# A change to a kernel

A Trainium2 kernel in Tile. Each change is traced through the code before it is run; then its result is given, and at the end why.

## The inputs

From the reference program:

~~~python
D_MODEL = 1024
BATCH = 1
SEQ = 1024
DEPTH = 2
N_META = 16
N_EVEN = (DEPTH + 1) // 2
N_ODD = DEPTH // 2
LRU_WIDTH = D_MODEL // 2
LRU_HEADS = 4
LRU_HEAD_DIM = LRU_WIDTH // LRU_HEADS
CONV_WIDTH = 4
LRU_C = 8.0
MLA_HEADS = 8
MLA_NOPE = 64
MLA_ROPE = 32
MLA_V = 64
MLA_Q_RANK = D_MODEL // 4
MLA_KV_RANK = D_MODEL // 8
ATTN_BLOCK = 128
EVEN_IN = 2 * LRU_WIDTH + MLA_Q_RANK + MLA_KV_RANK + MLA_ROPE
EVEN_MIX = LRU_WIDTH + MLA_HEADS * MLA_V
RET_HEADS = 4
RET_QK_DIM = D_MODEL // RET_HEADS
RET_V_DIM = 2 * RET_QK_DIM
RET_CHUNK = 128
RET_IN = 2 * RET_HEADS * RET_QK_DIM + 2 * RET_HEADS * RET_V_DIM
RET_MIX = RET_HEADS * RET_V_DIM
D_FF = 4 * D_MODEL
ROPE_BASE = 10000.0
DN_ALPHA = (2 * DEPTH) ** 0.25
DN_BETA = (8 * DEPTH) ** -0.25
EPS = 1e-5
NEG_INF = -1e30
kernel_name = 'hybrid_rglru_mla_retention_deepnorm'
_drawn_inputs = setup_inputs
def setup_inputs(seed: int = 0) -> dict:
    key = jax.random.key(seed)
    ks = iter(jax.random.split(key, 40))
    f32 = jnp.float32
    def nrm(shape, scale):
        return jax.random.normal(next(ks), shape, f32) * scale
    u = jax.random.uniform(next(ks), (N_EVEN, LRU_WIDTH), f32, minval=0.9, maxval=0.999)
    a_base = u ** (1.0 / LRU_C)
    lru_lambda = jnp.log(a_base) - jnp.log1p(-a_base)
    return {
        'x': nrm((BATCH, SEQ, D_MODEL), 1.0),
        'meta_tokens': nrm((N_META, D_MODEL), 1.0),
        'ev_w_in': nrm((N_EVEN, D_MODEL, EVEN_IN), D_MODEL ** -0.5),
        'ev_conv_w': nrm((N_EVEN, CONV_WIDTH, LRU_WIDTH), CONV_WIDTH ** -0.5),
        'ev_conv_b': nrm((N_EVEN, LRU_WIDTH), 0.02),
        'ev_w_rg_a': nrm((N_EVEN, LRU_HEADS, LRU_HEAD_DIM, LRU_HEAD_DIM), LRU_HEAD_DIM ** -0.5),
        'ev_b_rg_a': nrm((N_EVEN, LRU_WIDTH), 0.02),
        'ev_w_rg_x': nrm((N_EVEN, LRU_HEADS, LRU_HEAD_DIM, LRU_HEAD_DIM), LRU_HEAD_DIM ** -0.5),
        'ev_b_rg_x': nrm((N_EVEN, LRU_WIDTH), 0.02),
        'ev_lru_lambda': lru_lambda,
        'ev_q_norm_g': 1.0 + nrm((N_EVEN, MLA_Q_RANK), 0.02),
        'ev_w_uq': nrm((N_EVEN, MLA_Q_RANK, MLA_HEADS * (MLA_NOPE + MLA_ROPE)), MLA_Q_RANK ** -0.5),
        'ev_kv_norm_g': 1.0 + nrm((N_EVEN, MLA_KV_RANK), 0.02),
        'ev_w_ukv': nrm((N_EVEN, MLA_KV_RANK, MLA_HEADS * (MLA_NOPE + MLA_V)), MLA_KV_RANK ** -0.5),
        'ev_w_out': nrm((N_EVEN, EVEN_MIX, D_MODEL), DN_BETA * EVEN_MIX ** -0.5),
        'od_w_in': nrm((N_ODD, D_MODEL, RET_IN), D_MODEL ** -0.5),
        'od_w_out': nrm((N_ODD, RET_MIX, D_MODEL), DN_BETA * RET_MIX ** -0.5),
        'ln_mix_g': 1.0 + nrm((DEPTH, D_MODEL), 0.02),
        'ln_mix_b': nrm((DEPTH, D_MODEL), 0.02),
        'mlp_w1': nrm((DEPTH, D_MODEL, D_FF), D_MODEL ** -0.5),
        'mlp_w2': nrm((DEPTH, D_FF, D_MODEL), DN_BETA * D_FF ** -0.5),
        'ln_mlp_g': 1.0 + nrm((DEPTH, D_MODEL), 0.02),
        'ln_mlp_b': nrm((DEPTH, D_MODEL), 0.02),
    }
def setup_inputs(seed=0):
    import zlib
    import numpy as np
    out = dict(_drawn_inputs(seed))
    spreads = {}
    factors = {'ev_conv_b': 23.232,
     'ev_b_rg_a': 200.0,
     'ev_b_rg_x': 200.0,
     'ev_q_norm_g': 8.0,
     'ev_kv_norm_g': 8.0,
     'ev_w_rg_a': 30.456,
     'ev_lru_lambda': 23.488,
     'ev_conv_w': 8.0,
     'ev_w_rg_x': 8.0}
    for name, (base, spread) in spreads.items():
        noise = np.random.default_rng([zlib.crc32(name.encode()), seed]).standard_normal(out[name].shape)
        drawn = base * np.exp(spread * noise) if base else spread * noise
        out[name] = __import__('jax').numpy.asarray(drawn.astype(out[name].dtype))
    for name, factor in factors.items():
        out[name] = (out[name] * factor).astype(out[name].dtype)
    return out
~~~

## The kernel

This version passes the check below. Parts that the changes do not touch are left out, as marked.

~~~python
import math
from collections import deque
import numpy as np
import concourse.bass as bass
import concourse.tile as tile
from concourse import mybir
F32 = mybir.dt.float32
F32R = mybir.dt.float32r
AF = mybir.ActivationFunctionType
ALU = mybir.AluOpType
AX = mybir.AxisListType
P = 128
D = 1024
KT = D // P
META = 16
SEQ = 1024
T = META + SEQ
LRU = 512
HEADS = 8
RET = 4
FF = 4096
NB = FF // 512
ALPHA = 4.0 ** 0.25
EPS = 1e-5
SCALE = 96.0 ** -0.5
SLOT = T
NSLOT = 50
SPANS = [(0, 348), (348, 694), (694, 1040)]
HALVES = [(0, 512), (512, 1024)]
CHUNKS = [(0, 272), (272, 528), (528, 784), (784, 1040)]
CHUNKS_X = [(0, 256), (256, 512), (512, 768), (768, 1024)]
ATOK = [(128 * i, min(128 * i + 128, T)) for i in range(9)]
PARAMS = [
    ("cw", 16), ("cb", 4), ("ba", 4), ("bx", 4), ("lam", 4), ("qg", 2), ("kg", 1),
    ("g00", 8), ("b00", 8), ("g01", 8), ("b01", 8), ("g10", 8), ("b10", 8), ("g11", 8), ("b11", 8),
]
CONSTS = [("ident", 128), ("ones", 128), ("amask", 128), ("rmask", 128), ("ks", 36), ("eps", 1)]
def _offsets(fields):
    at, out = 0, {}
    for name, n in fields:
        out[name] = (at, n)
        at += n
    return out, at
def _mtiles(w):
    k, m = w.shape
    return np.ascontiguousarray(
        w.reshape(k // P, P, m // P, P).transpose(2, 1, 0, 3).reshape(m // P, P, k))
def _cols(v):
    return v.reshape(-1, P).T
def _rope_tables(half):
    inv = (10000.0 ** (-np.arange(half, dtype=np.float32) / np.float32(half)).astype(np.float64)).astype(np.float32)
    ang = (np.arange(T, dtype=np.float32)[:, None] * inv[None, :]).astype(np.float64)
    return np.cos(ang).astype(np.float32).T, np.sin(ang).astype(np.float32).T
def _shape_constants():
# ... lines 55 to 57 left out
    def put(name, v):
        a, n = off[name]
        c[:, a:a + n] = v
    idx = np.arange(P)
    put("ident", np.eye(P, dtype=np.float32))
    put("ones", 1.0 / D)
    put("amask", np.where(idx[None, :] <= idx[:, None], 0.0, -1e30))
    put("rmask", np.where(idx[None, :] >= idx[:, None], 1.0, 0.0))
    put("eps", EPS)
    lg = np.log((1.0 - 2.0 ** (-5.0 - np.arange(RET))).astype(np.float32)).astype(np.float64)
    ks = np.zeros((P, RET, 9))
    for j, (a, b) in enumerate(ATOK):
        ks[:b - a, :, j] = np.exp(-lg[None, :] * np.arange(a, b)[:, None]) / 16.0
    put("ks", ks.reshape(P, 36))
    out["consts"] = c
    co, si = _rope_tables(16)
    out["rope32"] = np.stack([np.tile(np.concatenate([co, co]), (4, 1)),
                              np.tile(np.concatenate([-si, si]), (4, 1))])
    co, si = _rope_tables(128)
    out["ropek"] = np.stack([co, si])
    g = np.exp(lg[:, None] * np.arange(META, T)[None, :])
    q = np.stack([co[:, META:], si[:, META:]]).astype(np.float64)
    out["ropeq"] = (q[None] * g[:, None, None, :]).astype(np.float32)
    return {k: np.ascontiguousarray(v, np.float32) for k, v in out.items()}
def _lay_out(inp):
    a = {}
    h = np.concatenate([inp["meta_tokens"], inp["x"][0]], axis=0)
    a["xT"] = h.reshape(T, KT, P).transpose(1, 2, 0)
    w = inp["ev_w_in"][0]
    a["win"] = _mtiles(w[:, :1408])
# ... lines 88 to 116 left out
    return {k: np.ascontiguousarray(v) for k, v in a.items()}
class _Slot:
    def __init__(self, t, i):
        self.t, self.i = t, i
    def __getitem__(self, key):
        return self.t[key]
    @property
    def f(self):
        return self.t.bitcast(F32)
class _Trunk:
    def __init__(self, tc, d, out, scratch, spill):
        self.tc, self.nc, self.d, self.out, self.scratch, self.spill = tc, tc.nc, d, out, scratch, spill
        self.n = 0
    def run(self):
        tc = self.tc
        with tc.tile_pool(name="const", bufs=1) as cp, tc.tile_pool(name="slots", bufs=1) as sp, \
                tc.tile_pool(name="psum", bufs=1, space=bass.MemoryType.PSUM) as pp:
            self.cp, self.sp, self.pp = cp, sp, pp
            self.free = deque(range(NSLOT))
            self.rr = {}
            self.plan()
            self.constants()
            x = self.load_x()
            y, acc = self.even_mixer(x)
            x, acc = self.mlp(0, y, acc, T, SPANS, CHUNKS, keep=False)
            x, acc = self.odd_mixer(x)
            self.mlp(1, x, acc, SEQ, HALVES, CHUNKS_X, keep=False, last=True)
    def name(self, s):
        self.n += 1
        return f"{s}_{self.n}"
    def slot(self, dt=F32, shape=(P, SLOT), rows=P):
        i = self.free.popleft()
        return _Slot(self.sp.tile(list(shape), dt, name=self.name("s"), tag=f"u{i}"), i)
    def drop(self, *slots):
        for s in slots:
            self.free.append(s.i)
    def bank(self, cls):
        i = self.rr.get(cls, 0)
        self.rr[cls] = i + 1
        tag = {"a": ("s0", "s1"), "b": ("s2", "s3"), "t": ("t0", "t1"),
               "all": ("s0", "s1", "s2", "s3")}[cls]
        tag = tag[i % len(tag)]
        shape = [P, 2, 512] if tag[0] == "t" else [P, 512]
        return self.pp.tile(shape, F32, name=self.name("p"), tag=tag)
    def plan(self):
        d = self.d
        u = []
        u += [d["win"][m] for m in (8, 9, 10)] + [d["wkpe"]]
        u += [d["win"][m] for m in (4, 5, 6, 7, 0)] + [d["wrg"]]
        u += [d["win"][m] for m in (1, 2, 3)] + [d["wuqp"], d["wuqn"], d["wukv"]]
        u += [d["wout0"][m] for m in range(8)]
        def mlp(l):
            w1 = [[d[f"w1_{l}"][4 * b + i] for i in range(4)] for b in range(NB)]
            w2 = [[d[f"w2_{l}"][4 * b + i] for i in range(4)] for b in range(NB)]
            o = list(w1[0])
            for b in range(NB):
                if b + 1 < NB:
                    o += w1[b + 1]
                o += w2[b]
            return o
        u += mlp(0)
        for h in range(RET):
            u += [d["wv1"][4 * h + i] for i in range(4)]
            u += [d["wk1"][2 * h + i] for i in range(2)]
            u += [d["wq1"][2 * h + i] for i in range(2)]
            u += [d["wg1"][4 * h + i] for i in range(4)]
        u += [d["wo1a"][m] for m in range(8)]
        u += [d["wo1b"][m] for m in range(8)]
        u += mlp(1)
        self.units = u
        self.raw, self.ready = {}, {}
        self.n_raw = self.n_ready = self.n_used = 0
    def _load(self):
        i = self.n_raw
        src = self.units[i]
        s = self.slot(F32, (P, 1024))
        n = src.shape[-1]
        self.nc.sync.dma_start(s[:, :n], src)
        self.raw[i] = (s, n)
        self.n_raw += 1
    def _split(self):
        i = self.n_ready
        s, n = self.raw.pop(i)
        hi, lo = self.slot(F32R, (P, 1024)), self.slot(F32R, (P, 1024))
        self.round(hi[:, :n], s[:, :n])
        self.nc.vector.tensor_sub(lo[:, :n], s[:, :n], hi.f[:, :n])
        self.drop(s)
        self.ready[i] = (hi, lo)
        self.n_ready += 1
    def round(self, out, in_):
        self.nc.scalar.copy(out, in_)
    def ahead(self, reserve, splits=3, raws=2):
        end = len(self.units)
        while self.n_ready < min(end, self.n_used + splits):
            need = 2 + (1 if self.n_raw <= self.n_ready else 0)
            if len(self.free) < need + reserve:
                break
            if self.n_raw <= self.n_ready:
                self._load()
            self._split()
        while self.n_raw < min(end, self.n_ready + raws) and len(self.free) > reserve:
            self._load()
    def weight(self, reserve=4, splits=2, raws=2):
        i = self.n_used
        if self.n_raw <= i:
            self._load()
        if self.n_ready <= i:
            self._split()
        self.n_used += 1
        self.ahead(reserve, splits, raws)
        return self.ready.pop(i)
    def mm3(self, ps, pairs):
        n = len(pairs)
        for i, ((wh, wl), (xh, xl)) in enumerate(pairs):
            self.nc.tensor.matmul(ps, wh, xh, start=(i == 0), stop=False)
            self.nc.tensor.matmul(ps, wh, xl, start=False, stop=False)
            self.nc.tensor.matmul(ps, wl, xh, start=False, stop=(i == n - 1))
    def gemm(self, ps, w, x, lo, hi, kts=None, k0=0):
        kts = range(len(x)) if kts is None else kts
        self.mm3(ps, [((w[0][:, (k0 + k) * P:(k0 + k + 1) * P], w[1][:, (k0 + k) * P:(k0 + k + 1) * P]),
                       (x[k][0][:, lo:hi], x[k][1][:, lo:hi])) for k in kts])
    def split(self, src, hi, lo, hif, lo_eng=None):
        self.round(hi, src)
        (lo_eng or self.nc.vector).tensor_sub(lo, src, hif)
    def constants(self):
        nc, d = self.nc, self.d
        for key, fields in (("params", PARAMS), ("consts", CONSTS)):
            off, n = _offsets(fields)
            t = self.cp.tile([P, n], F32, name=key)
            nc.gpsimd.dma_start(t, d[key])
            for name, (a, w) in off.items():
                setattr(self, name, t[:, a:a + w])
    def load_x(self):
# ... lines 250 to 252 left out
        for k in range(KT):
            raw, hi, lo = self.slot(), self.slot(F32R), self.slot(F32R)
            (nc.sync if k % 2 else nc.scalar).dma_start(raw[:, :], self.d["xT"][k])
            if k == 1:
                self._split()
# ... lines 258 to 265 left out
    def rstd(self, ps, scale, y, t, v):
        nc = self.nc
        nc.scalar.activation(y, ps, AF.Abs_reciprocal_sqrt, scale=scale, bias=self.eps)
        nc.vector.tensor_scalar(v, ps, -0.5 * scale, -0.5 * EPS, ALU.mult, ALU.add)
        nc.vector.tensor_mul(t, y, y)
        nc.vector.tensor_mul(t, t, v)
        nc.vector.scalar_tensor_tensor(y, t, 1.5, y, ALU.add, ALU.mult)
        return y
    def layer_norm(self, acc, lo, hi, g, b, x, keep, out=None):
        nc = self.nc
        w = hi - lo
        cols = slice(lo, hi)
        tmp, tmp2 = self.slot(), self.slot()
        s1 = tmp[:, 0:w]
# ... lines 280 to 284 left out
        nc.tensor.matmul(mean, self.ones, s1, start=True, stop=True)
# ... lines 286 to 312 left out
    def rows_of(self, x, func=AF.Copy, reserve=6):
        nc = self.nc
        w = self.weight(reserve=reserve)
        t = self.slot()
        for lo, hi in SPANS:
            ps = self.bank("all")[:, :hi - lo]
            self.gemm(ps, w, x, lo, hi)
            nc.scalar.activation(t[:, lo:hi], ps, func)
        self.drop(*w)
        return t
    def rope_tables(self):
        cs, sn = self.slot(), self.slot()
        self.nc.sync.dma_start(cs[:, :], self.d["rope32"][0])
        self.nc.sync.dma_start(sn[:, :], self.d["rope32"][1])
        return cs, sn
    def even_mixer(self, x):
# ... lines 329 to 333 left out
        kp, kph, kpl = self.slot(), self.slot(F32R), self.slot(F32R)
        for lo, hi in SPANS:
# ... lines 336 to 346 left out
        kn = self.latents(lat[2:], self.kg, 8.0)
# ... lines 348 to 386 left out
        for m in range(4):
# ... lines 388 to 393 left out
            nc.vector.tensor_tensor_scan(u[:, :], a[:, :], i[:, :], 0.0, ALU.mult, ALU.add)
            nc.gpsimd.tensor_mul(gate[m][:, :], gate[m][:, :], u[:, :])
            nc.sync.dma_start(self.spill[m], gate[m][:, :])
            self.drop(u, r, a, i, gate[m])
        y = self.attention(q, kn[0], kph, kpl)
        self.ahead(reserve=20)
        out = []
        for m in range(4):
            t = self.slot()
            nc.sync.dma_start(t[:, :], self.spill[m])
            h, l = self.slot(F32R), self.slot(F32R)
            self.split(t[:, :], h[:, :], l[:, :], h.f)
            self.drop(t)
            out.append((h, l))
        return self.out_proj(out + y)
    def softplus8(self):
        nc = self.nc
        t = self.cp.tile([P, 28], F32, name="sp")
        e, s, q, r, m, a, b = (t[:, 4 * i:4 * i + 4] for i in range(7))
        nc.scalar.activation(e, self.lam, AF.Abs)
        nc.scalar.activation(e, e, AF.Exp, scale=-1.0)
        nc.vector.tensor_scalar(s, e, 2.0, None, ALU.add)
        nc.vector.reciprocal(s, s)
        nc.vector.tensor_mul(s, s, e)
        nc.vector.tensor_mul(q, s, s)
        nc.vector.memset(r, 1.0 / 17)
        for n in (15, 13, 11, 9, 7, 5, 3, 1):
            nc.vector.tensor_mul(r, r, q)
            nc.vector.tensor_scalar(r, r, 1.0 / n, None, ALU.add)
        nc.vector.tensor_mul(r, r, s)
        nc.vector.tensor_scalar(m, self.lam, -1.0, 0.0, ALU.mult, ALU.max)
        nc.vector.tensor_scalar(r, r, 2.0, None, ALU.mult)
        nc.vector.tensor_add(m, m, r)
        nc.vector.tensor_scalar(a, m, 8.0, None, ALU.mult)
        nc.vector.tensor_scalar(b, m, -8.0, None, ALU.mult)
        return a, b
    def latents(self, lat, g, scale):
# ... lines 431 to 437 left out
        for lo, hi in SPANS:
            ps = self.bank("all")[:, :hi - lo]
            nc.tensor.matmul(ps, self.ones, s[:, lo:hi], start=True, stop=True)
            r = self.rstd(ps, scale, u[:, 0:hi - lo], u[:, 348:348 + hi - lo], s[:, lo:hi])
            for i, t in enumerate(lat):
                nc.vector.scalar_tensor_tensor(t[:, lo:hi], t[:, lo:hi], g[:, i:i + 1], r, ALU.mult, ALU.mult)
                h, l = out[i]
# ... lines 445 to 447 left out
    def queries(self, qn):
# ... lines 449 to 452 left out
        for j in range(2):
            f, h, l = self.slot(), self.slot(F32R), self.slot(F32R)
            for lo, hi in SPANS:
                t = self.bank("t")
                for n in range(2):
                    ps = t[:, n, :hi - lo]
# ... lines 459 to 462 left out
            nc.vector.tensor_add(f[:, :], f[:, :], h.f)
            nc.scalar.copy(h[:, :], f[:, :])
            nc.vector.tensor_sub(l[:, :], f[:, :], h.f)
            self.drop(f)
            pe.append((h, l))
        self.drop(*w, cs, sn)
        w = self.weight(reserve=12, splits=1, raws=0)
        q = []
        for g in range(4):
            ab = [(self.slot(F32R), self.slot(F32R)) for _ in range(2)]
            for lo, hi in SPANS:
                ps = self.bank("all")[:, :hi - lo]
                self.mm3(ps, [((w[0][:, 512 * k + 128 * g:][:, :P], w[1][:, 512 * k + 128 * g:][:, :P]),
                               (qn[k][0][:, lo:hi], qn[k][1][:, lo:hi])) for k in range(2)])
                self.nope(ps, ab, lo, hi)
            for e in range(2):
                j = (2 * g + e) % 4
                for n in range(2):
                    nc.gpsimd.dma_start(ab[e][n][64:96, :], pe[g // 2][n][32 * j:32 * j + 32, :])
            q += ab
        self.drop(*w)
        for t in pe + qn:
            self.drop(*t)
        return q
    def keys(self, kn, w, g, kph, kpl):
        ab = [(self.slot(F32R), self.slot(F32R)) for _ in range(2)]
        for e in range(2):
            for n, t in enumerate((kph, kpl)):
                self.nc.gpsimd.dma_start(ab[e][n][64:96, :], t[64:96, :])
        for lo, hi in SPANS:
            ps = self.bank("a")[:, :hi - lo]
            self.mm3(ps, [((w[0][:, 128 * g:128 * g + P], w[1][:, 128 * g:128 * g + P]),
                           (kn[0][:, lo:hi], kn[1][:, lo:hi]))])
            self.nope(ps, ab, lo, hi)
        return ab
    def attention(self, q, kn, kph, kpl):
        w = self.weight(reserve=50)
        ks, vs, y, todo = {}, {}, [], []
        ks[0] = self.keys(kn, w, 0, kph, kpl)
        vs[0] = self.values(kn, w, 0)
        for g in range(4):
            down, up = list(range(8, -1, -1)), list(range(9))
            for a, b in zip(down, up):
                todo += [(g, 0, a), (g, 1, b)]
        n = len(todo)
        p, pt, ops, left = {}, {}, {}, {}
        for g in range(4):
            for e in range(2):
                left[g, e] = [4, 4, 1]
        for t in range(-3, n):
            if 0 <= t + 3 < n:
                g, e, i = todo[t + 3]
                if g % 2 == 0 and g // 2 not in vs:
                    vs[g // 2] = self.values(kn, w, g // 2)
                if g not in ks:
                    ks[g] = self.keys(kn, w, g, kph, kpl)
                p[t + 3] = self.softmax(q[2 * g + e], ks[g][e], i)
            if 0 <= t + 1 < n:
                g, e, i = todo[t + 1]
                pt[t + 1] = self.turn(p.pop(t + 1), i)
            if t < 0:
                continue
            g, e, i = todo[t]
            if e == 0 and i == 8:
                y.append((self.slot(F32R), self.slot(F32R)))
            c = i // 4
            if (g, e, c) not in ops:
                ops[g, e, c] = self.bank("b")
            self.weigh(ops[g, e, c], pt.pop(t), vs[g // 2], (2 * g + e) % 4, i)
            left[g, e][c] -= 1
            if left[g, e][c] == 0:
                self.gather(ops.pop((g, e, c)), c, e, *y[g])
            if t % 18 == 17:
                for s in q[2 * g:2 * g + 2] + ks.pop(g):
                    self.drop(*s)
                if g % 2 == 1:
                    self.drop(*vs[g // 2])
        self.drop(*w, *kn, kph, kpl)
        return y
    def nope(self, ps, ab, lo, hi):
        nc = self.nc
        for e, rows in enumerate((slice(0, 64), slice(64, 128))):
            h, l = ab[e]
            nc.scalar.copy(h[0:64, lo:hi], ps[rows])
            nc.vector.tensor_sub(l[0:64, lo:hi], ps[rows], h.f[0:64, lo:hi])
    def values(self, kn, w, half):
        nc = self.nc
        v = [self.slot(F32R, (P, 4, 256)) for _ in range(5)]
        for i, (lo, hi) in enumerate(ATOK):
            n = hi - lo
            ps = self.bank("b")[:n, :256]
            c = slice(512 + 256 * half, 768 + 256 * half)
            self.mm3(ps, [((kn[0][:, lo:hi], kn[1][:, lo:hi]), (w[0][:, c], w[1][:, c]))])
            a, al = self.vtile(v, i)
            nc.scalar.copy(a[:n], ps)
            nc.vector.tensor_sub(al[:n], ps, a.bitcast(F32)[:n])
        return v
    def vtile(self, v, i):
        if i == 8:
            return v[4][:, 0, :], v[4][:, 1, :]
        return v[i // 4][:, i % 4, :], v[2 + i // 4][:, i % 4, :]
    def softmax(self, q, k, i):
        nc = self.nc
        rows = slice(0, 96)
        qa, nk = ATOK[i]
        r = nk - qa
        t = self.bank("t")
        if nk <= 512:
            parts = [(t[:r, 0, :nk], 0, nk)]
            views = [(t[:r, 0, :nk], 0, nk)]
        elif nk <= 1024:
            h = nk // 2
            parts = [(t[:r, 0, :h], 0, h), (t[:r, 1, :h], h, nk)]
            views = [(t[:r, :, :h], 0, nk)]
        else:
            e = self.bank("a")
            parts = [(t[:r, 0, :], 0, 512), (t[:r, 1, :], 512, 1024), (e[:r, :nk - 1024], 1024, nk)]
            views = [(t[:r, :, :], 0, 1024), (e[:r, :nk - 1024], 1024, nk)]
        for ps, a, b in parts:
            self.mm3(ps, [((q[0][rows, qa:nk], q[1][rows, qa:nk]), (k[0][rows, a:b], k[1][rows, a:b]))])
        ps, a, b = parts[-1]
        dg = ps[:, qa - a:nk - a]
        nc.vector.tensor_add(dg, dg, self.amask[:r, :r])
        p = self.slot()
        st = self.slot_small()
        mx, nb, ls, ri = (st[:r, n:n + 1] for n in range(4))
        for n, (vw, a, b) in enumerate(views):
            o = mx if n == 0 else nb
            nc.vector.reduce_max(o, vw, axis=AX.XY if len(vw.shape) == 3 else AX.X)
        if len(views) == 2:
            nc.vector.tensor_max(mx, mx, nb)
        nc.vector.tensor_scalar(nb, mx, -SCALE, None, ALU.mult)
        for n, (vw, a, b) in enumerate(views):
            o = p[:r, a:b]
            if len(vw.shape) == 3:
                o = o.rearrange("p (h n) -> p h n", h=2)
            nc.scalar.activation(o, vw, AF.Exp, scale=SCALE, bias=nb, accum_out=ls if n == 0 else mx)
        if len(views) == 2:
            nc.vector.tensor_add(ls, ls, mx)
        nc.vector.reciprocal(ri, ls)
        nc.gpsimd.tensor_scalar(p[:r, :nk], p[:r, :nk], ri, 1.0, ALU.mult, ALU.mult)
        return p
    def turn(self, p, i):
        nc = self.nc
        r = ATOK[i][1] - ATOK[i][0]
        kts = ATOK[:i + 1]
        out = []
        for c in range(0, len(kts), 4):
            grp = kts[c:c + 4]
            tp = self.bank("a").rearrange("p (j n) -> p j n", j=4)
            pt = self.slot(F32R, (P, 2, 4, 128))
            for j, (a, b) in enumerate(grp):
                nc.tensor.transpose(tp[:b - a, j, :r], p[:r, a:b], self.ident[:r, :r])
            n, m = grp[0][1] - grp[0][0], len(grp)
            nc.scalar.copy(pt[:n, 0, :m, :r], tp[:n, :m, :r])
            nc.vector.tensor_sub(pt[:n, 1, :m, :r], tp[:n, :m, :r], pt.f[:n, 0, :m, :r])
            out.append(pt)
        self.drop(p)
        return out
    def weigh(self, ops, pts, v, hv, i):
        nc = self.nc
        r = ATOK[i][1] - ATOK[i][0]
        oc = ops[:64, 128 * (i % 4):128 * (i % 4) + r]
        cc = slice(64 * hv, 64 * hv + 64)
        for j, (a, b) in enumerate(ATOK[:i + 1]):
            n = b - a
            vh, vl = self.vtile(v, j)
            pt = pts[j // 4]
            ph, pl = pt[:n, 0, j % 4, :r], pt[:n, 1, j % 4, :r]
            nc.tensor.matmul(oc, vh[:n, cc], ph, start=(j == 0), stop=False)
            nc.tensor.matmul(oc, vh[:n, cc], pl, start=False, stop=False)
            nc.tensor.matmul(oc, vl[:n, cc], ph, start=False, stop=(j == i))
        self.drop(*pts)
    def gather(self, ops, c, odd, yh, yl):
        nc = self.nc
        rows = slice(64, 128) if odd else slice(0, 64)
        a = 512 * c
        b = min(a + 512, T)
        nc.scalar.copy(yh[rows, a:b], ops[:64, :b - a])
        nc.vector.tensor_sub(yl[rows, a:b], ops[:64, :b - a], yh.f[rows, a:b])
    def slot_small(self):
        i = self.rr.get("small", 0)
        self.rr["small"] = i + 1
        return self.cp.tile([P, 4], F32, name=self.name("st"), tag=f"st{i % 6}")
    def out_proj(self, y):
        nc = self.nc
        acc = [self.slot() for _ in range(KT)]
        for m in range(KT):
            nc.gpsimd.dma_start(acc[m][:, :], self.d["xT"][m])
        ws = [self.weight(reserve=6, splits=8 - m) for m in range(KT)]
        for lo, hi in CHUNKS:
            for m in range(KT):
                ps = self.bank("b")[:, :hi - lo]
                self.gemm(ps, ws[m], y, lo, hi)
                nc.vector.scalar_tensor_tensor(acc[m][:, lo:hi], acc[m][:, lo:hi], ALPHA, ps, ALU.mult, ALU.add)
            if hi == T:
                for w in ws:
                    self.drop(*w)
            self.layer_norm(acc, lo, hi, self.g00, self.b00, y, True)
        return y, acc
    def mlp(self, l, x, acc, tt, spans, chunks, keep, last=False):
        nc = self.nc
        g, b_ = (self.g01, self.b01) if l == 0 else (self.g11, self.b11)
        def up(ps, r, h, lo, hi):
            nc.scalar.activation(r[:, lo:hi], ps, AF.Relu)
            nc.vector.tensor_mul(r[:, lo:hi], r[:, lo:hi], r[:, lo:hi])
            nc.scalar.copy(h[0][:, lo:hi], r[:, lo:hi])
            nc.vector.tensor_sub(h[1][:, lo:hi], r[:, lo:hi], h[0].f[:, lo:hi])
        def first_block(n):
            ws = [self.weight(reserve=4, splits=n - i) for i in range(n)]
            hs = [(self.slot(F32R), self.slot(F32R)) for _ in range(n)]
            rs = [self.slot() for _ in range(n)]
            for lo, hi in chunks:
                for i in range(n):
                    ps = self.bank("a")[:, :hi - lo]
                    self.gemm(ps, ws[i], x, lo, hi)
                    up(ps, rs[i], hs[i], lo, hi)
            for i in range(n):
                self.drop(*ws[i], rs[i])
            return hs
        def up_block(b):
            hs = first_block(3) if b == 0 else []
            for m in range(len(hs), 4):
                w = self.weight(reserve=3)
                h, r = (self.slot(F32R), self.slot(F32R)), self.slot()
                for lo, hi in spans:
                    ps = self.bank("a")[:, :hi - lo]
                    self.gemm(ps, w, x, lo, hi)
                    up(ps, r, h, lo, hi)
                self.drop(*w, r)
                hs.append(h)
            return hs
        def down(ps, m, lo, hi):
            nc.vector.tensor_add(acc[m][:, lo:hi], acc[m][:, lo:hi], ps)
        h = up_block(0)
        for b in range(NB):
            nxt = up_block(b + 1) if b + 1 < NB else None
            if b + 1 < NB:
                for m in range(0, KT, 2):
                    w = self.weight(reserve=3)
                    for j in range(2):
                        for lo, hi in spans:
                            ps = self.bank("b")[:, :hi - lo]
                            self.gemm(ps, w, h, lo, hi, k0=4 * j)
                            down(ps, m + j, lo, hi)
                    self.drop(*w)
            else:
                ws = [self.weight(reserve=4, splits=6 - m) for m in range(4)]
                for lo, hi in chunks:
                    for m in range(KT):
                        ps = self.bank("b")[:, :hi - lo]
                        self.gemm(ps, ws[m // 2], h, lo, hi, k0=4 * (m % 2))
                        down(ps, m, lo, hi)
                    if hi == tt:
                        for t in ws + h:
                            self.drop(*t)
                    self.layer_norm(acc, lo, hi, g, b_, x, keep, self.out if last else None)
            if b + 1 < NB:
                for t in h:
                    self.drop(*t)
            h = nxt
        if keep:
            return x, acc
        self.drop(*acc)
        return x, None
    def odd_mixer(self, x):
        nc, d = self.nc, self.d
        ck, sk = self.slot(), self.slot()
        nc.sync.dma_start(ck[:, :], d["ropek"][0])
        nc.sync.dma_start(sk[:, :], d["ropek"][1])
        kept = None
        for h in range(RET):
            v = self.ret_values(x)
            k = self.ret_rope(x, SPANS, 0, T, ck, sk)
            cq, sq = self.slot(F32, (P, SEQ)), self.slot(F32, (P, SEQ))
            nc.sync.dma_start(cq[:, :], d["ropeq"][h, 0])
            nc.sync.dma_start(sq[:, :], d["ropeq"][h, 1])
            q = self.ret_rope(x, HALVES, META, SEQ, cq, sq)
            self.drop(cq, sq)
# ... lines 742 to 765 left out
        acc = []
# ... lines 767 to 785 left out
        for lo, hi in CHUNKS_X:
# ... lines 787 to 795 left out
    def reload(self, h):
        out = []
        for m in range(4):
            t = (self.slot(F32R, (P, SEQ)), self.slot(F32R, (P, SEQ)))
            for n in range(2):
                self.nc.gpsimd.dma_start(t[n][:, :], self.scratch[4 * h + m, n])
            out.append(t)
        return out
# ... lines 804 to 807 left out
        for i, (lo, hi) in enumerate(ATOK):
# ... lines 809 to 818 left out
    def rtile(self, v, i):
        if i == 8:
            return v[8][:, 0, :], v[8][:, 1, :]
        return v[i // 2][:, i % 2, :], v[4 + i // 2][:, i % 2, :]
    def ret_rope(self, x, spans, off, n, cs, sn):
# ... lines 824 to 826 left out
        for lo, hi in spans:
            c = hi - lo
            t = self.bank("t")
            for j in range(2):
                self.gemm(t[:, j, :c], w[j], x, off + lo, off + hi)
# ... lines 832 to 837 left out
            nc.vector.tensor_add(b[:, 0, :c], b[:, 0, :c], a[:, 1, :c])
            for j, s in enumerate((a, b)):
                oh, ol = out[j]
                self.split(s[:, 0, :c], oh[:, lo:hi], ol[:, lo:hi], oh.f[:, lo:hi])
# ... lines 842 to 845 left out
    def retain(self, h, q, k, v):
        nc = self.nc
        o = [self.slot(F32, (P, SEQ)) for _ in range(4)]
        for half in range(2):
            base = 512 * half
            end = META + base + 512
            ops = [self.bank("t") for _ in range(2)]
            tiles = [(a, min(b, end)) for a, b in ATOK if a < end]
            def scores(j):
                a, b = tiles[j]
                r = b - a
                at = a - META - base
                lo = max(0, at)
                n = 512 - lo
                ps = self.bank("a")[:r, :n]
                self.mm3(ps, [((k[e][0][:, a:b], k[e][1][:, a:b]),
                               (q[e][0][:, base + lo:base + 512], q[e][1][:, base + lo:base + 512])) for e in range(2)])
                s = self.slot(F32R, (P, 2, 512))
                ks = self.ks[:r, 9 * h + j:9 * h + j + 1]
                m0 = lo - at
                d0 = max(0, r - m0)
                if d0:
                    f = self.slot(F32, (P, 128))
                    nc.vector.scalar_tensor_tensor(f[:r, :d0], ps[:, :d0], ks, self.rmask[:r, m0:r], ALU.mult, ALU.mult)
                    self.split(f[:r, :d0], s[:r, 0, :d0], s[:r, 1, :d0], s.f[:r, 0, :d0])
                    self.drop(f)
                if d0 < n:
                    nc.scalar.activation(s[:r, 0, d0:n], ps[:, d0:], AF.Copy, scale=ks)
                    nc.vector.scalar_tensor_tensor(s[:r, 1, d0:n], ps[:, d0:], ks, s.f[:r, 0, d0:n], ALU.mult, ALU.subtract)
                return s, r, lo, n
            cur = scores(0)
            for j in range(len(tiles)):
                nxt = scores(j + 1) if j + 1 < len(tiles) else None
                s, r, lo, n = cur
                vh, vl = self.rtile(v, j)
                for m in range(4):
                    ps = ops[m // 2][:, m % 2, lo:512]
                    c = slice(128 * m, 128 * m + 128)
                    nc.tensor.matmul(ps, vh[:r, c], s[:r, 0, :n], start=(j == 0), stop=False)
                    nc.tensor.matmul(ps, vh[:r, c], s[:r, 1, :n], start=False, stop=False)
                    nc.tensor.matmul(ps, vl[:r, c], s[:r, 0, :n], start=False, stop=(j == len(tiles) - 1))
                self.drop(s)
                cur = nxt
            for m in range(4):
                src, dst = ops[m // 2][:, m % 2, :], o[m][:, base:base + 512]
                if m % 2:
                    nc.vector.tensor_copy(dst, src)
                else:
                    nc.scalar.copy(dst, src)
        a, u, tmp = self.slot(F32, (P, SEQ)), self.slot(F32, (P, SEQ)), self.slot(F32, (P, SEQ))
        nc.scalar.activation(a[:, :], o[0][:, :], AF.Square)
# ... lines 897 to 899 left out
        nc.scalar.activation(tmp[:, :], o[3][:, :], AF.Square)
        nc.gpsimd.tensor_add(u[:, :], u[:, :], tmp[:, :])
        nc.vector.tensor_add(a[:, :], a[:, :], u[:, :])
        ps = self.bank("t")
        for lo, hi in HALVES:
            c = slice(lo, hi)
            nc.tensor.matmul(ps[:, lo // 512, :], self.ones, a[:, c], start=True, stop=True)
            r = self.rstd(ps[:, lo // 512, :], 2.0, u[:, c], tmp[:, c], a[:, c])
            for m in range(4):
                nc.vector.tensor_mul(o[m][:, c], o[m][:, c], r)
        self.drop(a, u, tmp)
        return o
def _build(nc, arrays):
    d = {}
    for name, a in arrays.items():
        d[name] = nc.dram_tensor(f"in_{name}", a.shape, F32, kind="ExternalInput").ap()
    out = nc.dram_tensor("out_0", (KT, P, SEQ), F32, kind="ExternalOutput").ap()
    scratch = nc.dram_tensor("y_scratch", (12, 2, P, SEQ), F32R, kind="Internal").ap()
    spill = nc.dram_tensor("r_scratch", (4, P, T), F32, kind="Internal").ap()
    with tile.TileContext(nc) as tc:
        _Trunk(tc, d, out, scratch, spill).run()
def kernel(**inputs):
    import concourse.bacc as bacc
    from concourse.bass_utils import run_bass_kernel_spmd
    arrays = _lay_out({k: np.asarray(v) for k, v in inputs.items()})
    arrays.update(_shape_constants())
    nc = bacc.Bacc("TRN2", target_bir_lowering=False, num_devices=1)
    _build(nc, arrays)
    r = run_bass_kernel_spmd(nc, [{f"in_{k}": v for k, v in arrays.items()}], core_ids=[0])
    y = r.results[0]["out_0"]
    return np.ascontiguousarray(y.transpose(2, 0, 1)).reshape(1, SEQ, D)
~~~

## The check

Each version is built for the chip and then run in the instruction-level simulator with its race detector on. The run must end, and the outputs must be finite and agree with the reference within bounds. A version can fail by a data race, a semaphore race, a deadlock, NaN or inf, wrong values, a read of memory that it has not written, or a refusal by the build. The simulator fills memory that was never written with NaN and refuses most reads of bytes that still belong to an earlier tile. Tile gives a tile its slot at its first write; tiles of one tag take their slots in the order in which the code first writes them, while other ready work may be reordered; a deadlock over slots is found when the kernel is built.

## Change 1, to the kernel above

~~~diff
--- before.py
+++ after.py
@@ -29,6 +29,9 @@
 HALVES = [(0, 512), (512, 1024)]
 CHUNKS = [(0, 272), (272, 528), (528, 784), (784, 1040)]
 CHUNKS_X = [(0, 256), (256, 512), (512, 768), (768, 1024)]
+LEAD = 4
+QT = 116
+QTOK = [(QT * i, min(QT * i + QT, T)) for i in range(9)]
 ATOK = [(128 * i, min(128 * i + 128, T)) for i in range(9)]
 PARAMS = [
     ("cw", 16), ("cb", 4), ("ba", 4), ("bx", 4), ("lam", 4), ("qg", 2), ("kg", 1),
@@ -133,6 +136,7 @@
                 tc.tile_pool(name="psum", bufs=1, space=bass.MemoryType.PSUM) as pp:
             self.cp, self.sp, self.pp = cp, sp, pp
             self.free = deque(range(NSLOT))
+            self.rings = [sp.ring(4 * SLOT, name=f"u{i}") for i in range(NSLOT)]
             self.rr = {}
             self.plan()
             self.constants()
@@ -146,7 +150,7 @@
         return f"{s}_{self.n}"
     def slot(self, dt=F32, shape=(P, SLOT), rows=P):
         i = self.free.popleft()
-        return _Slot(self.sp.tile(list(shape), dt, name=self.name("s"), tag=f"u{i}"), i)
+        return _Slot(self.rings[i].tile(list(shape), dt, name=self.name("s")), i)
     def drop(self, *slots):
         for s in slots:
             self.free.append(s.i)
@@ -154,7 +158,7 @@
         i = self.rr.get(cls, 0)
         self.rr[cls] = i + 1
         tag = {"a": ("s0", "s1"), "b": ("s2", "s3"), "t": ("t0", "t1"),
-               "all": ("s0", "s1", "s2", "s3")}[cls]
+               "all": ("s0", "s1", "s2", "s3"), "r": ("s0", "s1"), "c": ("s2",), "o": ("s3",)}[cls]
         tag = tag[i % len(tag)]
         shape = [P, 2, 512] if tag[0] == "t" else [P, 512]
         return self.pp.tile(shape, F32, name=self.name("p"), tag=tag)
@@ -484,60 +488,65 @@
         for t in pe + qn:
             self.drop(*t)
         return q
-    def keys(self, kn, w, g, kph, kpl):
+    def key_tiles(self, kph, kpl):
         ab = [(self.slot(F32R), self.slot(F32R)) for _ in range(2)]
         for e in range(2):
             for n, t in enumerate((kph, kpl)):
                 self.nc.gpsimd.dma_start(ab[e][n][64:96, :], t[64:96, :])
+        return ab
+    def keys(self, kn, w, g, ab):
         for lo, hi in SPANS:
-            ps = self.bank("a")[:, :hi - lo]
+            ps = self.bank("r")[:, :hi - lo]
             self.mm3(ps, [((w[0][:, 128 * g:128 * g + P], w[1][:, 128 * g:128 * g + P]),
                            (kn[0][:, lo:hi], kn[1][:, lo:hi]))])
             self.nope(ps, ab, lo, hi)
         return ab
     def attention(self, q, kn, kph, kpl):
         w = self.weight(reserve=50)
+        kb = [self.key_tiles(kph, kpl) for _ in range(2)]
+        self.drop(kph, kpl)
         ks, vs, y, todo = {}, {}, [], []
-        ks[0] = self.keys(kn, w, 0, kph, kpl)
+        ks[0] = self.keys(kn, w, 0, kb[0])
         vs[0] = self.values(kn, w, 0)
         for g in range(4):
-            down, up = list(range(8, -1, -1)), list(range(9))
-            for a, b in zip(down, up):
-                todo += [(g, 0, a), (g, 1, b)]
+            for a in range(9):
+                todo += [(g, 0, 8 - a), (g, 1, a)]
         n = len(todo)
-        p, pt, ops, left = {}, {}, {}, {}
-        for g in range(4):
-            for e in range(2):
-                left[g, e] = [4, 4, 1]
-        for t in range(-3, n):
-            if 0 <= t + 3 < n:
-                g, e, i = todo[t + 3]
-                if g % 2 == 0 and g // 2 not in vs:
+        sc, p, pt, acc = {}, {}, {}, None
+        L = LEAD
+        for t in range(-L, n):
+            if 0 <= t + L < n:
+                g, e, i = todo[t + L]
+                if g not in ks:
+                    ks[g] = self.keys(kn, w, g, kb[g % 2])
+                if g // 2 not in vs:
                     vs[g // 2] = self.values(kn, w, g // 2)
-                if g not in ks:
-                    ks[g] = self.keys(kn, w, g, kph, kpl)
-                p[t + 3] = self.softmax(q[2 * g + e], ks[g][e], i)
+                sc = self.scores(q[2 * g + e], ks[g][e], i)
             if 0 <= t + 1 < n:
-                g, e, i = todo[t + 1]
-                pt[t + 1] = self.turn(p.pop(t + 1), i)
+                pt[t + 1] = self.turn(p.pop(t + 1), todo[t + 1][2])
+            if 0 <= t + L < n:
+                p[t + L] = self.softmax(sc, todo[t + L][2])
             if t < 0:
                 continue
             g, e, i = todo[t]
-            if e == 0 and i == 8:
+            if t % 18 == 0:
                 y.append((self.slot(F32R), self.slot(F32R)))
-            c = i // 4
-            if (g, e, c) not in ops:
-                ops[g, e, c] = self.bank("b")
-            self.weigh(ops[g, e, c], pt.pop(t), vs[g // 2], (2 * g + e) % 4, i)
-            left[g, e][c] -= 1
-            if left[g, e][c] == 0:
-                self.gather(ops.pop((g, e, c)), c, e, *y[g])
+                acc = self.bank("o")
+            r = QTOK[i][1] - QTOK[i][0]
+            oc = acc[:64, 256 * e + 128 * (t // 2 % 2):][:, :r]
+            self.weigh(oc, pt.pop(t), vs[g // 2], (2 * g + e) % 4, i)
+            self.gather(oc, i, e, *y[g])
             if t % 18 == 17:
-                for s in q[2 * g:2 * g + 2] + ks.pop(g):
+                for s in q[2 * g:2 * g + 2]:
                     self.drop(*s)
+                if g == 2:
+                    for s in ks[1]:
+                        self.drop(*s)
                 if g % 2 == 1:
                     self.drop(*vs[g // 2])
-        self.drop(*w, *kn, kph, kpl)
+        for s in ks[2]:
+            self.drop(*s)
+        self.drop(*w, *kn)
         return y
     def nope(self, ps, ab, lo, hi):
         nc = self.nc
@@ -548,9 +557,9 @@
     def values(self, kn, w, half):
         nc = self.nc
         v = [self.slot(F32R, (P, 4, 256)) for _ in range(5)]
-        for i, (lo, hi) in enumerate(ATOK):
+        for i, (lo, hi) in enumerate(QTOK):
             n = hi - lo
-            ps = self.bank("b")[:n, :256]
+            ps = self.bank("r")[:n, :256]
             c = slice(512 + 256 * half, 768 + 256 * half)
             self.mm3(ps, [((kn[0][:, lo:hi], kn[1][:, lo:hi]), (w[0][:, c], w[1][:, c]))])
             a, al = self.vtile(v, i)
@@ -561,25 +570,32 @@
         if i == 8:
             return v[4][:, 0, :], v[4][:, 1, :]
         return v[i // 4][:, i % 4, :], v[2 + i // 4][:, i % 4, :]
-    def softmax(self, q, k, i):
-        nc = self.nc
+    def scores(self, q, k, i):
         rows = slice(0, 96)
-        qa, nk = ATOK[i]
+        qa, nk = QTOK[i]
         r = nk - qa
-        t = self.bank("t")
         if nk <= 512:
-            parts = [(t[:r, 0, :nk], 0, nk)]
-            views = [(t[:r, 0, :nk], 0, nk)]
+            t = self.bank("c")
+            parts = views = [(t[:r, :nk], 0, nk)]
         elif nk <= 1024:
+            t = self.bank("t")
             h = nk // 2
             parts = [(t[:r, 0, :h], 0, h), (t[:r, 1, :h], h, nk)]
             views = [(t[:r, :, :h], 0, nk)]
         else:
-            e = self.bank("a")
-            parts = [(t[:r, 0, :], 0, 512), (t[:r, 1, :], 512, 1024), (e[:r, :nk - 1024], 1024, nk)]
-            views = [(t[:r, :, :], 0, 1024), (e[:r, :nk - 1024], 1024, nk)]
+            t = self.bank("t")
+            e = self.bank("c")
+            h = qa // 2
+            parts = [(t[:r, 0, :h], 0, h), (t[:r, 1, :h], h, qa), (e[:r, :r], qa, nk)]
+            views = [(t[:r, :, :h], 0, qa), (e[:r, :r], qa, nk)]
         for ps, a, b in parts:
             self.mm3(ps, [((q[0][rows, qa:nk], q[1][rows, qa:nk]), (k[0][rows, a:b], k[1][rows, a:b]))])
+        return parts, views
+    def softmax(self, sc, i):
+        nc = self.nc
+        parts, views = sc
+        qa, nk = QTOK[i]
+        r = nk - qa
         ps, a, b = parts[-1]
         dg = ps[:, qa - a:nk - a]
         nc.vector.tensor_add(dg, dg, self.amask[:r, :r])
@@ -604,42 +620,47 @@
         return p
     def turn(self, p, i):
         nc = self.nc
-        r = ATOK[i][1] - ATOK[i][0]
-        kts = ATOK[:i + 1]
+        r = QTOK[i][1] - QTOK[i][0]
+        kts = QTOK[:i + 1]
         out = []
-        for c in range(0, len(kts), 4):
-            grp = kts[c:c + 4]
-            tp = self.bank("a").rearrange("p (j n) -> p j n", j=4)
+        g = -(-len(kts) // (-(-len(kts) // 4)))
+        for c in range(0, len(kts), g):
+            grp = kts[c:c + g]
+            tp = self.bank("r").rearrange("p (j n) -> p j n", j=4)
             pt = self.slot(F32R, (P, 2, 4, 128))
             for j, (a, b) in enumerate(grp):
                 nc.tensor.transpose(tp[:b - a, j, :r], p[:r, a:b], self.ident[:r, :r])
+                out.append((pt, j))
             n, m = grp[0][1] - grp[0][0], len(grp)
-            nc.scalar.copy(pt[:n, 0, :m, :r], tp[:n, :m, :r])
-            nc.vector.tensor_sub(pt[:n, 1, :m, :r], tp[:n, :m, :r], pt.f[:n, 0, :m, :r])
-            out.append(pt)
+            full = [j for j, (a, b) in enumerate(grp) if b - a == n]
+            for j0, j1, n in [(0, len(full), n)] + [(j, j + 1, b - a) for j, (a, b) in enumerate(grp) if b - a < n]:
+                nc.scalar.copy(pt[:n, 0, j0:j1, :r], tp[:n, j0:j1, :r])
+                nc.vector.tensor_sub(pt[:n, 1, j0:j1, :r], tp[:n, j0:j1, :r], pt.f[:n, 0, j0:j1, :r])
         self.drop(p)
         return out
-    def weigh(self, ops, pts, v, hv, i):
-        nc = self.nc
-        r = ATOK[i][1] - ATOK[i][0]
-        oc = ops[:64, 128 * (i % 4):128 * (i % 4) + r]
+    def weigh(self, oc, pts, v, hv, i):
+        nc = self.nc
+        r = QTOK[i][1] - QTOK[i][0]
         cc = slice(64 * hv, 64 * hv + 64)
-        for j, (a, b) in enumerate(ATOK[:i + 1]):
+        for j, (a, b) in enumerate(QTOK[:i + 1]):
             n = b - a
             vh, vl = self.vtile(v, j)
-            pt = pts[j // 4]
-            ph, pl = pt[:n, 0, j % 4, :r], pt[:n, 1, j % 4, :r]
+            pt, s = pts[j]
+            ph, pl = pt[:n, 0, s, :r], pt[:n, 1, s, :r]
             nc.tensor.matmul(oc, vh[:n, cc], ph, start=(j == 0), stop=False)
             nc.tensor.matmul(oc, vh[:n, cc], pl, start=False, stop=False)
             nc.tensor.matmul(oc, vl[:n, cc], ph, start=False, stop=(j == i))
-        self.drop(*pts)
-    def gather(self, ops, c, odd, yh, yl):
+        done = []
+        for pt, _ in pts:
+            if pt not in done:
+                done.append(pt)
+        self.drop(*done)
+    def gather(self, oc, i, odd, yh, yl):
         nc = self.nc
         rows = slice(64, 128) if odd else slice(0, 64)
-        a = 512 * c
-        b = min(a + 512, T)
-        nc.scalar.copy(yh[rows, a:b], ops[:64, :b - a])
-        nc.vector.tensor_sub(yl[rows, a:b], ops[:64, :b - a], yh.f[rows, a:b])
+        a, b = QTOK[i]
+        nc.scalar.copy(yh[rows, a:b], oc)
+        nc.vector.tensor_sub(yl[rows, a:b], oc, yh.f[rows, a:b])
     def slot_small(self):
         i = self.rr.get("small", 0)
         self.rr["small"] = i + 1
@@ -648,7 +669,7 @@
         nc = self.nc
         acc = [self.slot() for _ in range(KT)]
         for m in range(KT):
-            nc.gpsimd.dma_start(acc[m][:, :], self.d["xT"][m])
+            nc.sync.dma_start(acc[m][:, :], self.d["xT"][m])
         ws = [self.weight(reserve=6, splits=8 - m) for m in range(KT)]
         for lo, hi in CHUNKS:
             for m in range(KT):
@@ -916,7 +937,7 @@
     out = nc.dram_tensor("out_0", (KT, P, SEQ), F32, kind="ExternalOutput").ap()
     scratch = nc.dram_tensor("y_scratch", (12, 2, P, SEQ), F32R, kind="Internal").ap()
     spill = nc.dram_tensor("r_scratch", (4, P, T), F32, kind="Internal").ap()
-    with tile.TileContext(nc) as tc:
+    with tile.TileContext(nc, schedule_with_timeline_sim=True) as tc:
         _Trunk(tc, d, out, scratch, spill).run()
 def kernel(**inputs):
     import concourse.bacc as bacc
~~~

### Trace

1. Hunks in order.
 - LEAD=4 and QTOK: 116-token tiles, the last being 928..1040 (112).
 - `rings` replaces tags u0..u49 with one ring each, 4*SLOT = 4160 bytes; `slot` takes `self.rings[i].tile`.
 - `bank` gains r=(s0,s1), c=(s2), o=(s3).
 - `keys` is split: `key_tiles` DMAs rows 64:96 once into two sets of four slots, and `keys` rewrites rows 0:64 of `kb[g % 2]`.
 - `attention` has a new pipeline with separate `scores`, one `acc` bank per g, a gather per tile and new drops.
 - `values`, `scores`, `softmax`, `turn`, `weigh` and `gather` move to QTOK.
 - `out_proj` loads acc through sync.
 - TileContext gets a timeline option.

2. Ring size. The largest request is [P,1040] fp32 = 4160 bytes; (P,4,256) and (P,2,4,128) are 4096 bytes each. All fit, and the ring holds one such tile at a time. Fifty slots are 208000 bytes, the per-slot size the old tags also needed. The const pool gains nothing.

3. Score shapes.
 - i=0: nk=116, bank c.
 - i=3: nk=464, bank c.
 - i=4: qa=464, nk=580, h=290; the diagonal is columns 174..290 of the second part.
 - i=7: nk=928, h=464, diagonal 348..464.
 - i=8: qa=928, h=464, parts 0..464, 464..928 and e of 112 columns; the diagonal is e[:,0:112].
 Views (t[:r,:,:h]) cover 0..nk, or 0..qa for i=8, with even halves. Every part stays in a 512-column bank, and the mask slice is at most 116 square.

4. `turn`. Length 9 gives ceil(9/4)=3 and g=3, so three groups; lengths 5 and 6 give g=3, lengths 7 and 8 give g=4; lengths up to 4 make one group. For i=8 the last group is tiles 6,7,8: full=[0,1] is copied with n=116, then j=2 with n=112. `weigh` reads exactly those rows. Nothing unwritten is read.

5. `acc` bank. oc sits at columns 256*e + 128*(t//2 % 2), with r at most 116 wide. Does start=True of a later group hurt a neighbour? The Trainium skill's PSUM page says first_mm clears the bits of the bank and quadrants, not the data. Each group ends within its `weigh` before the next begins, so no open sum is lost. Rows 0:64 are written and only those are read. Copies beside matmuls in one bank are ordered by Tile's bank tracking.

6. Reused key rows. g=2 rewrites kb[0] rows 0:64 at t=32 (t+4=36), after the last g=0 scores, traced at t=13. Rows 64:96 stay from `key_tiles`, which read kph and kpl before `self.drop(kph, kpl)`. The old readers of kb[0] precede the write in program order, so the dependency is tracked. kb[1] is rewritten for g=3 at t+4=54, i.e. t=50, after the g=1 scores.

7. Slot peak. At t=32, w 2, kn 2, kb 8, q 12, v 10, y 4, p up to 4 and pt up to 4 come to 46 of 50. The weight call uses reserve=50, so it adds nothing. Parts of `queries` are left out; no shortage shows in the printed lines.

8. Drops of the key sets. Question: is each set dropped after its last use? `if g == 2: for s in ks[1]: self.drop(*s)` runs at t=53. `keys` returns `ab`, so ks[1] and ks[3] are the same lists, kb[1]. Scores of g=3 are todo[54]..todo[71], traced at t=50..67. At t=53 only todo[54..57] have been traced; todo[58..71] still read kb[1]. The set idle by then is kb[0], whose last reads were at t=49, and it is dropped only after the loop through `ks[2]`. So four live slots go back to `self.free`.

9. Does the deque hand them out before t=67? Live at the end of t=53, as far as the printed lines show: w 2, kn 2, kb 8, q[6:8] 4, vs[1] 5, y 6, p[55..57] 3, pt[54] 3 (i=8), total 33. So at most 17 free entries stand ahead of the four kb[1] slots, with the q drops among them. Allocations follow, on that count.
 - t=54: turn todo[55] (i=0) 1, p 1, y 2: 4.
 - t=55: todo[56] (i=7) 2, p 1: 7.
 - t=56: todo[57] (i=1) 1, p 1: 9.
 - t=57: todo[58] (i=6) 3 in all: 12.
 - t=58: 2 more: 14.
 - t=59: todo[60] (i=5) 3: 17.
 - t=60: turn todo[61] (i=3) takes the first kb[1] slot for pt, and softmax of todo[64] takes the second for p.
 - t=61: todo[62] (i=4) takes the remaining two.
 If the left-out parts held a few slots more, reuse would only come sooner; a few fewer would still land before t=67, since about 2.7 slots leave per step.

10. What the reuse does. The new tile lies in the same 4160-byte ring as the kb[1] tile, so its first write needs the old tile released, and a release depends on all its accessors, the scores of todo[65..71] included. Take p of todo[64]=(3,0,i=3): its exp writes p, so it waits for those scores. Its score tile is in bank c (s2), a single buffer, which that exp reads. todo[66]=(3,0,i=2) also needs bank c for its scores, and those scores read kb[1]. So the exp of 64 waits for the scores of 66, and the scores of 66 wait for the bank held until the exp of 64. No reordering of ready work opens this cycle.

11. Could it instead be a stale read of kb[1] after overwriting? That would need the ring to give up the bytes while readers traced later remain. The release rule gives a wait, not an overwrite, so the cycle is met first. A refused read is the weaker alternative.

12. Remaining places. `done` compares _Slot objects by identity, so each pt is dropped once. Values in `bank("r")` of 256 columns fit. The sync DMA of xT is an uncast fp32 load and legal. The `tile` timeline option alters order only.

13. Weighing. The only fault found is the early return of kb[1], certain given the deque count and independent of schedule. The forecast is a deadlock over slots, found while building, with a refused read of another tile's bytes as the lesser possibility.

Verdict before the run: it deadlocks (chance of passing: 4 in 100).

### Result

The version deadlocked.

~~~text
DeadlockException: Deadlock detected!
Tile s_784_5235 (needed by I-5243, InstDMACopy from kernel.py::672) is waiting for a slot of tag 'u25_89_2' of pool 'slots' (bufs=1); live tiles on the bytes of that tag's free slots: s_221_1734.
Tile s_785_5236 (needed by I-5244, InstDMACopy from kernel.py::672) is waiting for a slot of tag 'u26_90_2' of pool 'slots' (bufs=1); live tiles on the bytes of that tag's free slots: s_222_1735.
Tile s_786_5237 (needed by I-5245, InstDMACopy from kernel.py::672) is waiting for a slot of tag 'u24_88_6' of pool 'slots' (bufs=1); live tiles on the bytes of that tag's free slots: s_223_1736.
Tile s_787_5238 (needed by I-5246, InstDMACopy from kernel.py::672) is waiting for a slot of tag 'u46_110_4' of pool 'slots' (bufs=1); live tiles on the bytes of that tag's free slots: s_224_1737.
Tile s_788_5239 (needed by I-5247, InstDMACopy from kernel.py::672) is waiting for a slot of tag 'u44_108_10' of pool 'slots' (bufs=1); live tiles on the bytes of that tag's free slots: s_493_3424.
Tile s_789_5240 (needed by I-5248, InstDMACopy from kernel.py::672) is waiting for a slot of tag 'u47_111_11' of pool 'slots' (bufs=1); live tiles on the bytes of that tag's free slots: s_494_3425.
Tile s_801_5271 (needed by I-5273, InstTensorCopy from kernel.py::211) is waiting for a slot of tag 'u39_103_3' of pool 'slots' (bufs=1); live tiles on the bytes of that tag's free slots: s_179_1420.
Tile s_2086_18026 (needed by I-18027, InstDMACopy from kernel.py::198) is waiting for a slot of tag 'u45_109_14' of pool 'slots' (bufs=1); live tiles on the bytes of that tag's free slots: s_665_4509.
Tile p_711_4823 (needed by I-4824, InstMatmult from kernel.py::235) is waiting for a slot of tag 's2' of pool 'psum' (bufs=1); all of that tag's slots are held by p_699_4741.
Tile p_718_4865 (needed by I-4866, InstMatmult from kernel.py::235) is waiting for a slot of tag 't1' of pool 'psum' (bufs=1); all of that tag's slots are held by p_692_4701.
[cut]
~~~

## Trying a fix

Trace steps 8 to 10 found this fault. Bank s2 is wanted by p_711, held by p_699: the scores of todo[66] behind todo[64]. The set kb[1], dropped at g == 2, still serves g=3. A repair must drop kb[0] there and kb[1] after the loop.

~~~diff
--- before.py
+++ after.py
@@ -541,9 +541,9 @@
                     self.drop(*s)
                 if g == 2:
-                    for s in ks[1]:
+                    for s in ks[2]:
                         self.drop(*s)
                 if g % 2 == 1:
                     self.drop(*vs[g // 2])
-        for s in ks[2]:
+        for s in ks[3]:
             self.drop(*s)
         self.drop(*w, *kn)
~~~

The last scores on kb[0] are traced at t=49, before the drop at t=53; those on kb[1] end at t=67, before the drop after the loop. Every wait on these slots then points back in the code. Each drop still returns four slots, so the counts do not change. The remaining risk is a fault that the deadlock hid, in the rings, the shared accumulator bank or a left-out line. The printed lines show none, so a pass is likely. Chance of passing: 88 in 100.

The patched version passed the check.

The run passed, so it confirms the two edited drops, and nothing else in the message was a second fault. It does not prove the rings, the timeline option or the move to sync alone, and the patched version was not run on a chip. The patch cures the fault and adds no order: one idle key set still comes back at t=53. The try says that a repair must drop kb[0] there, which is too strict. The fault needs only that kb[1] is kept for its readers; kb[0] is idle after t=49 and could also be dropped after the loop. The printed code shows no other place to mend.

## Why change 1 failed

Group parity decides which set is idle, and the rule comes from the code: `ks[g] = self.keys(kn, w, g, kb[g % 2])` returns the list it was given, so two entries of `ks` name one set. Before the change `keys` took four new slots for each group, and `ks.pop(g)` returned only the finished group's own. On a slot reused too early, a wait points forward in the code.

On a chip. The build stops while the instructions are being ordered, so no program exists and nothing reaches a chip.

The trace in hindsight. The forecast was right, with the right cause. Step 8 decided it, and step 10 named the pair of score tiles that the message prints. The slot count of step 9 recounts correctly from the printed lines. Step 7's sum of 46 is a bound for t=32 but not the peak: at t=35 the two i=8 tiles, todo[35] and todo[36], hold six pt slots, and with three p slots and the raw weight tile still held the total is 48 of 50, which still fits. Step 10 overstates one thing. Each kb[1] tile belongs to one head, `ks[g][e]`, so the slot that step 9 gives to p of todo[64], the second tile of e=0, has among later readers only the scores of todo[66], [68] and [70], not all of todo[65..71]. The wait on todo[66] stands under that count.

Step 9 leans on left-out parts for slots still held. p_692, the todo[63] bank, is also stuck, so reuse may have begun a little before t=60, which the step allowed for. Step 12's "alters order only" is a guess. The result settles step 11's doubt: a wait comes first, not a stale read. The patched version passed with only the two key sets exchanged in their drops, which bears out step 8.

To carry over. When per-group buffers become a double-buffered set indexed by `g % 2`, work out which set each drop releases, and check that every reader of it, including those of the next groups that the pipeline lead traces ahead, comes in the code before its slots are handed out again. A drop placed after the last reader ensures this.
